# A change to a kernel

A Trainium2 kernel in raw Bass. Each change is traced through the code before it is run; then its result is given, and at the end why.

## The inputs

From the reference program:

~~~python
D_MODEL = 1024
BATCH = 1
SEQ = 512
DEPTH = 2
GRID_W = 64
CTX_LEN = 256
HEAD_DIM = 64
MIX_W = D_MODEL
Q_BLOCK = 128
ROPE_THETA = 10000.0
DIFF_HEADS = MIX_W // 2 // (2 * HEAD_DIM)
DIFF_QK = DIFF_HEADS * 2 * HEAD_DIM
DIFF_V = DIFF_HEADS * 2 * HEAD_DIM
GQA_HEADS = MIX_W // 2 // HEAD_DIM
GQA_KV_HEADS = max(1, GQA_HEADS // 4)
GQA_GROUP = GQA_HEADS // GQA_KV_HEADS
GQA_Q = GQA_HEADS * HEAD_DIM
GQA_KV_W = GQA_KV_HEADS * HEAD_DIM
AB_Q = DIFF_QK + GQA_Q
AB_KV = DIFF_QK + DIFF_V + 2 * GQA_KV_W
AB_OUT = DIFF_V + GQA_Q
WINDOW = 128
WIN_HEADS = MIX_W // 2 // HEAD_DIM
WIN_KV_HEADS = max(1, WIN_HEADS // 4)
WIN_GROUP = WIN_HEADS // WIN_KV_HEADS
WIN_Q = WIN_HEADS * HEAD_DIM
WIN_KV_W = WIN_KV_HEADS * HEAD_DIM
NA_HEADS = MIX_W // 2 // HEAD_DIM
NA_W = NA_HEADS * HEAD_DIM
NA_ROWS_MAX = 8
NA_COLS = 16
CD_Q = WIN_Q + NA_W
CD_KV = 2 * WIN_KV_W + 2 * NA_W
CD_OUT = WIN_Q + NA_W
N_GROUPS = 4
EXPERTS_PER_GROUP = 8
TOP_K_IN_GROUP = 2
MOE_BLOCK = 128
def setup_inputs(seed=0):
    out = dict(first_inputs(seed))
    for name, value in second_inputs(seed + 1).items():
        if name != "x":
            out[name + "_2"] = value
    return out
def setup_inputs(seed=0):
    import zlib
    import numpy as np
    out = dict(_drawn_inputs(seed))
    spreads = {}
    factors = {'mod_b': 3.254,
     'diff_lambda': 5.607,
     'diff_subln_g': 8.0,
     'gqa_qk_g': 24.886,
     'win_sink': 59.336,
     'na_rpb': 64.0,
     'moe_b_group': 28.322,
     'moe_b_router': 21.578,
     'b_alpha_2': 2.874,
     'gla_norm_g_2': 6.053,
     'b_gate_2': 8.0,
     'post_mix_g_2': 3.43,
     'pre_ffn_g_2': 3.343,
     'post_ffn_g_2': 50.572,
     'ff_conv_b_2': 4.932}
    for name, (base, spread) in spreads.items():
        noise = np.random.default_rng([zlib.crc32(name.encode()), seed]).standard_normal(out[name].shape)
        drawn = base * np.exp(spread * noise) if base else spread * noise
        out[name] = jnp.asarray(drawn.astype(out[name].dtype))
    for name, factor in factors.items():
        out[name] = (out[name] * factor).astype(out[name].dtype)
    return out
~~~

## The kernel

This version passes the check below. Parts that the changes do not touch are left out, as marked.

~~~python
from contextlib import ExitStack
import math
import numpy as np
import concourse.bass as bass
from concourse import mybir
F32 = mybir.dt.float32
I32 = mybir.dt.int32
ALU = mybir.AluOpType
ACT = mybir.ActivationFunctionType
AX = mybir.AxisListType
ds = bass.ds
P = 128
D = 1024
C = D // P
LAT, CTX = 512, 256
TOK = LAT + CTX
NLAT, NCTX = LAT // P, CTX // P
NTILE = NLAT + NCTX
DEPTH = 2
HD = 64
# ... lines 21 to 24 left out
NG, EPG = 4, 8
NE = NG * EPG
# ... lines 27 to 33 left out
class Steps:
    def __init__(self, eng, sem):
        self.eng, self.sem, self.n = eng, sem, 0
    def __call__(self, ins):
        self.n += 1
        ins.then_inc(self.sem, 1)
        self.eng.wait_ge(self.sem, self.n)
    def settle(self):
        self.n += 1
        self.eng.sem_inc(self.sem, 1)
        self.eng.wait_ge(self.sem, self.n)
    def restart(self):
        self.eng.sem_clear(self.sem)
        self.n = 0
class Phase:
    POOL = 52
    FIRST = 150
    count = 0
# ... lines 52 to 62 left out
    def sb(self, name, shape, dt=F32):
        return self.stack.enter_context(self.nc.sbuf_tensor(f"{name}_{Phase.count}", shape, dt))
    def ps(self, name, shape, dt=F32):
        return self.stack.enter_context(self.nc.psum_tensor(f"{name}_{Phase.count}", shape, dt))
    def sem(self, name):
        s = self.stack.enter_context(self.nc.semaphore(f"{name}_{Phase.count}", num=self.base + self.used))
# ... lines 69 to 85 left out
def projection_phase(nc, g, l, srcs, qT, kT, V, na_bias, share):
# ... lines 87 to 118 left out
    with Phase(nc) as ph:
# ... lines 120 to 135 left out
        keep = None if first_l else ph.sb("keep", [P, HD])
# ... lines 137 to 150 left out
        row_in = ph.sems("row_in", NTILE)
# ... lines 152 to 188 left out
        def _(sp):
# ... lines 190 to 197 left out
            def load_gate_row(v):
                sp.dma_start(gate[:, v], g["mods"][0, v:v + 1, 5 * D:6 * D].broadcast_to([P, D])).then_inc(gate_in[v], 16)
            def load_piece(j):
                dl, m = j // 6, j % 6
                src = g["mod_w"][dl].rearrange("(p k) n -> p k n", p=P)
                for half in range(2):
                    sp.dma_start(mw[:, j % 2, half * 4:half * 4 + 4], src[:, half * 4:half * 4 + 4, m * D:(m + 1) * D]).then_inc(mw_in[j % 2][half], 16)
# ... lines 205 to 208 left out
            if first_l:
# ... lines 210 to 216 left out
                for s in range(4):
                    sp.dma_start(mod[32 * s:32 * s + 2], mod_b[s:s + 1].broadcast_to([2, NP, 256])).then_inc(bias_in, 16)
# ... lines 219 to 230 left out
            if not first_l:
# ... lines 232 to 234 left out
                for i, x in enumerate((g["ln_g"], g["ln_b"])):
                    sp.dma_start(lrow[:, i], x[0, 1:2, :].broadcast_to([P, D])).then_inc(lrow_in, 16)
# ... lines 237 to 255 left out
            for n in range(N):
                if not first_l and n == 2:
                    sp.wait_ge(var_ready, NTILE)
# ... lines 259 to 272 left out
            if not first_l:
                sp.wait_ge(h_stored, 16 * NTILE)
# ... lines 275 to 285 left out
        def _(pe):
# ... lines 287 to 311 left out
            def turn_cols(dl):
                pe.wait_ge(added, 6 * dl + 2)
                for i in range(4):
                    strip = slice(32 * i, 32 * i + 2)
# ... lines 316 to 361 left out
            pe.wait_ge(movedA, NTILE if first_l else NLAT)
            if not first_l:
                value_tile(NLAT - 1)
            if first_l:
                pe.wait_ge(movedD, NTILE)
# ... lines 367 to 369 left out
            for n in range(N):
# ... lines 371 to 373 left out
                if not first_l and width(n) > LAT:
                    pe.wait_ge(movedA, NTILE)
# ... lines 376 to 399 left out
        def _(act):
            if first_l:
                act.wait_ge(vec_in, 32)
                act.activation(act_vec[:].rearrange("p k v -> p v k"), vec[:], ACT.Silu).then_inc(silu_done, 1)
# ... lines 404 to 436 left out
            if first_l:
# ... lines 438 to 441 left out
                act.wait_ge(movedD, NTILE)
# ... lines 443 to 503 left out
        def _(dve):
# ... lines 505 to 551 left out
            def add_bias(j):
                dve.wait_ge(pieced, j + 1)
                for s in range(4):
                    strip = slice(32 * s, 32 * s + 2)
# ... lines 556 to 562 left out
            if first_l:
# ... lines 564 to 568 left out
                dve.wait_ge(movedA, NTILE)
# ... lines 570 to 612 left out
            for n in range(N + 1):
# ... lines 614 to 626 left out
                for i in flips_after(n) if n < N else ():
                    if i == 0:
                        dve.wait_ge(h_stored, 16 * NTILE)
# ... lines 630 to 632 left out
def attention_phase(nc, g, l, srcs, qT, kT, V, logits, na_bias):
# ... lines 634 to 679 left out
    with Phase(nc) as ph:
# ... lines 681 to 725 left out
        def _(sp):
            ph.clear_other_pool(sp)
            if diff:
                sp.dma_start(r[:, 0:4 * HD],
                             g["diff_lambda"].rearrange("o a b -> o (a b)").broadcast_to([P, 4 * HD])).then_inc(first_in, 16)
                sp.dma_start(sub_g[:], g["diff_subln_g"].broadcast_to([P, P])).then_inc(first_in, 16)
            else:
                for to, k in ((0, 0), (1, 1), (4, 2)):
                    sp.dma_start(band[:, to], g["win_mask"][P:2 * P, tile(k)]).then_inc(first_in, 16)
                sp.dma_start(sink[:], g["win_sink"].broadcast_to([P, 8])).then_inc(first_in, 16)
# ... lines 736 to 740 left out
            sp.dma_start(wr[:, :, 0:NG], g["moe_w_group"][l].rearrange("(p k) n -> p k n", p=P)).then_inc(const_in, 16)
            sp.dma_start(wr[:, :, NG:36], g["moe_w_router"][l].rearrange("(p k) n -> p k n", p=P)).then_inc(const_in, 16)
            sp.dma_start(rb[:, 0:NG], g["moe_b_group"][l:l + 1, :].broadcast_to([P, NG])).then_inc(const_in, 16)
            sp.dma_start(rb[:, NG:36], g["moe_b_router"][l:l + 1, :].broadcast_to([P, NE])).then_inc(const_in, 16)
            for v in range(nv):
                for j, m in enumerate((2, 3, 4)):
                    sp.dma_start(mrow[:, v, j], g["mods"][l, v:v + 1, m * D:(m + 1) * D].broadcast_to([P, D])).then_inc(const_in, 16)
            sp.dma_start(lrow[:, 0], g["ln_g"][l, 0:1, :].broadcast_to([P, D])).then_inc(const_in, 16)
            sp.dma_start(lrow[:, 1], g["ln_b"][l, 0:1, :].broadcast_to([P, D])).then_inc(const_in, 16)
# ... lines 750 to 903 left out
        def _(act):
            def exp(u):
# ... lines 906 to 909 left out
                for b in range(2):
                    e = E[:, u % NB, b]
                    if last_l:
                        w1 = w + 1 if banded(where(u)[1]) else w
# ... lines 914 to 950 left out
            def move_f(n):
                if n:
                    act.wait_ge(routed, n)
                for half in range(2):
                    act.wait_ge(f_turned, 2 * n + half + 1)
                    act.activation(fT[:, half * 4:half * 4 + 4].rearrange("p k n -> p (k n)"), pS[half][:, 1024:1536], ACT.Copy).then_inc(f_moved, 1)
# ... lines 957 to 969 left out
        def _(dve):
# ... lines 971 to 1019 left out
            def subtract(u):
# ... lines 1021 to 1055 left out
            for u in range(U):
                n, p = where(u)
                subtract(u + 1)
# ... lines 1059 to 1082 left out
            for n in range(total):
# ... lines 1084 to 1098 left out
                dve.tensor_scalar(r[:], r[:], mv[:, 0:1], mv[:, 3:4], ALU.subtract, ALU.mult).then_inc(n_ready, 1)
# ... lines 1100 to 1108 left out
            dve.tensor_tensor(logits[:, 0:total, :], pO[:, 0:36 * total].rearrange("p (t n) -> p t n", n=36),
                              rb[:].rearrange("p (o n) -> p o n", o=1).broadcast_to([P, total, 36]), ALU.add)
def layer_norm_rows(dve, step, r, f, bn, mv, lrow, var_ready, root_ready, n):
# ... lines 1112 to 1116 left out
    step(dve.tensor_scalar(f[:], r[:], mv[:, 0:1], mv[:, 3:4], ALU.subtract, ALU.mult))
    step(dve.tensor_tensor(f[:], f[:], lrow[:, 0], ALU.mult))
BIG = 1 << 20
# ... lines 1120 to 1125 stand in the diff
def units(nt):
    return NE + 2 * nt * P // UNIT
def loads_before(l, i):
    b = i % SLOTS
    return l * len(range(b, NE, SLOTS)) + i // SLOTS
# ... lines 1131 to 1134 left out
        self.room, self.at = room, W13 + W2
    def sb(self, ph, name, shape):
        n = math.prod(shape[1:])
        if self.at + n > self.room.shape[1]:
            return ph.sb(name, shape)
        x = self.room[:, self.at:self.at + n]
        self.at += n
        if len(shape) == 3:
            return x.rearrange("p (a b) -> p a b", a=shape[1])
        return x.rearrange("p (a b c) -> p a b c", a=shape[1], b=shape[2]) if len(shape) == 4 else x
def load_gate(sp, g, l, i, e):
    b = i % SLOTS
    for j, name in enumerate(("moe_w1", "moe_w3")):
        sp.dma_start(slot_of(g, "w13", b)[:, j], g[name][l, ds(e, 1)].rearrange("a (p k) n -> p (a k) n", p=P)).then_inc(g["w13_in"][b], 16)
def load_down(sp, g, l, i, e):
    b = i % SLOTS
    sp.dma_start(slot_of(g, "w2", b)[:], g["moe_w2"][l, ds(e, 1)].rearrange("a (p k) n -> p (a k) n", p=P)).then_inc(g["w2_in"][b], 16)
def routing_phase(nc, g, l, nt, logits, share, gather_at, scatter_at, unit_end, rest):
    T = nt * P
    NU = units(nt)
    with Phase(nc) as ph:
        x = rest.sb(ph, "x", [P, nt, NE])
        ohg = ph.sb("ohg", [P, nt, NG])
        oh = rest.sb(ph, "oh", [P, 2, nt, NE])
        both = rest.sb(ph, "both", [P, nt, NE])
# ... lines 1160 to 1166 stand in the diff
        item = ph.sb("item", [P, 2, nt])
# ... lines 1168 to 1194 stand in the diff
        order = ph.sem("order")
        block = ph.block()
        counts = pR[0:NE].rearrange("p a n -> p (a n)")[:, nt * NE:(nt + 1) * NE + 1]
        @block.gpsimd
        def _(pool):
            step = Steps(pool, order_p)
# ... lines 1201 to 1223 stand in the diff
            act.activation(m[:, :, 4:8], m[:, :, 4:8], ACT.Exp).then_inc(exp_out, 1)
            act.wait_ge(exp_in, 2)
            act.activation(m[:, :, 9:10], m[:, :, 9:10], ACT.Exp).then_inc(exp_out, 1)
        @block.tensor
        def _(pe):
# ... lines 1229 to 1233 left out
            last.then_inc(ranked, 1)
            pe.wait_ge(listed, 1)
            pe.matmul(pL[:].rearrange("p a n -> p (a n)"), ones[0:NE, :], listing[:, 0:2].rearrange("p a n -> p (a n)"), start=True, stop=True).then_inc(placed, 1)
# ... lines 1237 to 1246 stand in the diff
            dve.wait_ge(const_in, 64)
            gl = logits[:, 0:nt, 0:NG]
            el = logits[:, 0:nt, NG:36]
            def wide(ap, n):
                return ap.broadcast_to([P, nt, n])
            def row(ap, n):
                return ap.rearrange("p (o n) -> p o n", o=1).broadcast_to([P, nt, n])
            def first_max(src, n, m_at, out):
                step(dve.tensor_reduce(m[:, :, m_at:m_at + 1], src, AX.X, ALU.max))
                step(dve.tensor_tensor(tmp[:, :, 0:n], src, wide(m[:, :, m_at:m_at + 1], n), ALU.is_equal))
                step(dve.tensor_tensor(tmp[:, :, 0:n], tmp[:, :, 0:n], row(down[:, 0:n], n), ALU.mult))
# ... lines 1258 to 1263 stand in the diff
            step(dve.tensor_scalar(iota_i[:], iota_i[:], 5, None, ALU.arith_shift_right))
            dve.tensor_copy(strip[:], iota_i[:, P:P + 1])
            step(dve.tensor_copy(place_of[:], iota_i[:, 0:P]))
            dve.scalar_tensor_tensor(out=place_of[:], in0=place_of[:], scalar=-float(UNIT), in1=count[:], op0=ALU.mult, op1=ALU.add)
            first_max(gl, NG, 0, ohg[:])
            dve.tensor_tensor(m[:, :, 4:8], gl, wide(m[:, :, 0:1], NG), ALU.subtract).then_inc(exp_in, 1)
            step(dve.tensor_scalar(ohg[:], ohg[:], -1.0, -NEG, ALU.add, ALU.mult))
            for e in range(NG):
                last = dve.tensor_tensor(x[:, :, e * EPG:(e + 1) * EPG], el[:, :, e * EPG:(e + 1) * EPG],
                                         wide(ohg[:, :, e:e + 1], EPG), ALU.add)
# ... lines 1274 to 1282 left out
            dve.tensor_tensor(m[:, :, 9:10], m[:, :, 2:3], m[:, :, 1:2], ALU.subtract).then_inc(exp_in, 1)
            dve.wait_ge(exp_out, 1)
            step(dve.tensor_reduce(m[:, :, 10:11], m[:, :, 4:8], AX.X, ALU.add))
            dve.wait_ge(exp_out, 2)
            step(dve.tensor_scalar(m[:, :, 11:12], m[:, :, 9:10], 1.0, None, ALU.add))
            step(dve.tensor_tensor(m[:, :, 10:11], m[:, :, 10:11], m[:, :, 11:12], ALU.mult))
# ... lines 1289 to 1295 stand in the diff
            dve.tensor_reduce(by_count[:], above[:], AX.X, ALU.add)
            step(dve.tensor_scalar(need[:], need[:], 31.0 / 64, MAGIC, ALU.add, ALU.add))
            step(dve.tensor_scalar(need[:], need[:], MAGIC, None, ALU.subtract))
            dve.tensor_scalar(listing[:, 0], rank_at[:], by_count[:], need[:], ALU.is_equal, ALU.mult)
            dve.tensor_scalar(listing[:, 1], rank_at[:], by_count[:], token[0:NE, 0:1], ALU.is_equal, ALU.mult).then_inc(listed, 1)
            dve.tensor_scalar(above[:], rank_at[:], by_count[:], None, ALU.is_equal)
# ... lines 1302 to 1310 left out
            step(dve.tensor_tensor(first[:], end[:], sequence[:, 0], ALU.subtract))
# ... lines 1312 to 1314 left out
            dve.tensor_copy(unit_end[:, 0:NE], end[:])
            dve.tensor_copy(unit_end[:, NE + 1:2 * NE + 1], sequence[:, 1])
            step(dve.tensor_scalar(odd[:], end[:, NE - 1:NE], 1.0, None, ALU.add))
            step(dve.tensor_copy(unit_end[:, NE:NE + 1], odd[:]))
            step(dve.tensor_scalar(unit_end[:, NE:NE + 1], unit_end[:, NE:NE + 1], 1, None, ALU.arith_shift_right))
            dve.tensor_scalar(unit_end[:, NE - 1:NE], unit_end[:, NE:NE + 1], 1, None, ALU.arith_shift_left)
            dve.wait_ge(spread, 1)
            step(dve.tensor_copy(first[:], pF[:]))
            for k in range(2):
                last = dve.tensor_tensor(vals[:, k, :, 0, 0:NE], oh[:, k], row(first[:], NE), ALU.mult)
            step(last)
            for k in range(2):
                last = dve.tensor_reduce(own[:, k].rearrange("p (t o) -> p t o", o=1), vals[:, k, :, 0, 0:NE], AX.X, ALU.add)
            step(last)
            step(dve.tensor_copy(integer[:], rank[:]))
            step(dve.tensor_scalar(integer[:], integer[:], 5, None, ALU.arith_shift_right))
# ... lines 1331 to 1355 stand in the diff
    NU = units(nt)
    XW = YW = D // STRIPS
    w13_in, w2_in = g["w13_in"], g["w2_in"]
    with Phase(nc) as ph:
        at_x = ph.sb("at_x", [P, 2], I32)
# ... lines 1361 to 1368 stand in the diff
        pY = ph.ps("pY", [P, 512])
        x_turned, hidden, silu, gated, h_turned, multiplied, y_moved, order = (
            ph.sem(n) for n in ("x_turned", "hidden", "silu", "gated", "h_turned", "multiplied", "y_moved", "order"))
# ... lines 1372 to 1388 stand in the diff
                sp.wait_ge(hidden, done)
                load_gate(sp, g, l, i, e)
                sp.wait_ge(multiplied, done)
                load_down(sp, g, l, i, e)
        @block.gpsimd
        def _(pool):
            last_row, last_out = pool.to_reg(STRIPS * T - 1), pool.to_reg(2 * STRIPS * T - 1)
            step = Steps(pool, order)
            x_rows = g["f"][0:T, :].rearrange("t (s n) -> (t s) n", s=STRIPS)
            y_rows = g["y"][0:2 * T, :].rearrange("t (s n) -> (t s) n", s=STRIPS)
            def gather(u, b):
                step(pool.tensor_copy(at_x[:, b:b + 1], gather_at[:, ds(u, 1)]))
                pool.indirect_dma_start(out=xg[:, b], out_offset=None, in_=x_rows,
                                        in_offset=bass.IndirectOffsetOnAxis(ap=at_x[:, b:b + 1], axis=0),
                                        bounds_check=last_row, oob_is_err=False).then_inc(x_in[b], 16)
            def scatter(b):
                pool.indirect_dma_start(out=y_rows, out_offset=bass.IndirectOffsetOnAxis(ap=at_y[:, b:b + 1], axis=0),
                                        in_=y[:, b], in_offset=None, bounds_check=last_out, oob_is_err=False).then_inc(y_out[b], 16)
# ... lines 1407 to 1409 left out
            step(pool.memset(at_y[:], BIG))
            step(pool.memset(y[:], 0.0))
            for b in range(2):
                scatter(b)
# ... lines 1414 to 1421 stand in the diff
                    pool.wait_ge(y_out[b], 16 * (p + 1))
# ... lines 1423 to 1428 stand in the diff
        @block.tensor
        def _(pe):
            start = 0
            for i in range(NE):
                b = i % SLOTS
                end = end_of(pe, i)
                pe.wait_ge(w13_in[b], 32 * (loads_before(l, i) + 1))
                with pe.Fori(start, end) as u:
                    pe.wait_ge(x_turned, u + 1)
                    for k in range(C):
                        for s in range(STRIPS):
                            last = pe.matmul(pH[strip(s), 0:2 * P].rearrange("p (j n) -> p j n", j=2), xT[:, k, :],
# ... lines 1441 to 1448 stand in the diff
                    last.then_inc(multiplied, 1)
                start = end
        @block.scalar
        def _(act):
            n = pairs_of(act)
            with act.Fori(0, n) as p:
# ... lines 1455 to 1461 stand in the diff
        @block.vector
        def _(dve):
            def turn_x(p, b):
                dve.wait_ge(x_in[b], 16 * (p + 1))
                dve.transpose(xT[:], xg[:, b].rearrange("p (c k) -> p k c", k=C)).then_inc(x_turned, 1)
            turn_x(0, 0)
            n = pairs_of(dve)
# ... lines 1469 to 1478 stand in the diff
NCH = LAT // GCH
GLA_Q, GLA_V, GLA_A = 256, 512, 16
# ... lines 1481 to 1483 left out
def combine_turn_phase(nc, g, l, share, gain, hT, rc):
    with Phase(nc) as ph:
# ... lines 1486 to 1493 left out
        pT = [ph.ps(f"pT{i}", [P, 1024]) for i in range(2)]
        gate_in, lrow_in, gcol_in, eps_set, order, squared = (ph.sem(n) for n in ("gate_in", "lrow_in", "gcol_in", "eps_set", "order", "squared"))
        row_in = ph.sems("row_in", NLAT)
        pV = [ph.ps(f"pV{i}", [P, 512]) for i in range(2)]
# ... lines 1498 to 1502 left out
        def tile(t):
            return slice(t * P, (t + 1) * P)
        @block.sync
        def _(sp):
            ph.clear_other_pool(sp)
            for t in range(NLAT):
                for j, src in enumerate((g["y"][tile(t), :], g["y"][tile(t + NLAT), :], g["h_mid"][tile(t), :])):
                    sp.dma_start(y[:, t, j], src).then_inc(row_in[t], 16)
                if t == 0:
                    sp.dma_start(gate[:], g["mods"][l, 0:1, 5 * D:6 * D].broadcast_to([P, D])).then_inc(gate_in, 16)
                if t == 2:
                    load_weights(sp, g, 0)
                if t == 1:
                    for i, x in enumerate((g["ln_g"], g["ln_b"])):
                        sp.dma_start(lrow[:, i], x[l, 1:2, :].broadcast_to([P, D])).then_inc(lrow_in, 16)
# ... lines 1518 to 1527 left out
            sp.dma_start(rc["count"][:], g["count"][:, 0:32]).then_inc(small_in, 16)
            sp.dma_start(rc["token"][:], g["token"]).then_inc(small_in, 16)
            sp.dma_start(rc["pos"][:], g["positions_2"].broadcast_to([P, LAT])).then_inc(small_in, 16)
# ... lines 1531 to 1653 left out
        step(dve.scalar_tensor_tensor(out=ang[:], in0=cos[:], scalar=-c, in1=ang[:], op0=ALU.mult, op1=ALU.add))
# ... lines 1655 to 1660 left out
ROPE_JOB, GATE_JOB, MIX_JOB = 6, 15, 24
RING = 2
def load_weights(sp, g, j):
    slot = g["ring"][:, j % RING]
# ... lines 1665 to 1667 left out
    elif j < MIX_JOB:
        i, part = (j - GATE_JOB) // 3, (j - GATE_JOB) % 3
        if part < 2:
            src = g["w_gate_2"][0].rearrange(by_row, p=P)[:, :, i * D + part * 512:i * D + part * 512 + 512]
        else:
            slot = slot.rearrange("p k n -> p (k n)").rearrange("p (k n) -> p k n", n=D)
# ... lines 1674 to 1677 left out
    sp.dma_start(slot, src).then_inc(g["ring_in"][j % RING], 16)
def loads_of(j):
    return 16 * (j // RING + 1)
def recurrent_phase(nc, g, hT, yT, cos, sin, rc):
    BLK = 32
    SHORT = 6 * 2 * BLK
    with Phase(nc) as ph:
        wa, wu, ba, ones, gn, cw, count, token, pos, inv, gv = (
# ... lines 1686 to 1698 left out
        S = ph.sb("S", [P, NLAT - 1, GH, P])
        part, red = ph.sb("part", [P, 2, 6, 64]), ph.sb("red", [P, P])
# ... lines 1701 to 1915 left out
        def _(dve):
            step = Steps(dve, order)
            def assemble(t):
# ... lines 1919 to 1927 left out
                dve.tensor_reduce(red[:].rearrange("p (b n o) -> p b n o", b=2, o=1), part[:].rearrange("p b s n -> p b n s"), AX.X, ALU.add).then_inc(reduced, 1)
# ... lines 1929 to 2000 left out
            dve.tensor_tensor(blocks(ki, P), x[:, :, P - 1:P].broadcast_to([P, 2 * NLAT, P]), x, ALU.subtract).then_inc(rel, 1)
            for i, w in enumerate(LEVELS):
# ... lines 2003 to 2005 left out
                dve.tensor_tensor(a[:, :, w:2 * w], x[:, :, w:2 * w], pivot, ALU.subtract).then_inc(rel, 1)
# ... lines 2007 to 2098 left out
def merge_phase(nc, g, hT, yT, QK, dv, merged, mask, bias):
    H, S3 = 4, 3
    DSC = 128.0 ** -0.5
    NU = H * NLAT
    def segments(t):
        out, at = [], 0
# ... lines 2105 to 2116 left out
    with Phase(nc) as ph:
# ... lines 2118 to 2131 left out
        def last_output(j):
            i, part = (j - GATE_JOB) // 3, (j - GATE_JOB) % 3
# ... lines 2134 to 2289 left out
def feed_forward_phase(nc, g, merged, hT):
# ... lines 2291 to 2293 left out
    with Phase(nc) as ph:
# ... lines 2295 to 2306 left out
        const_in, x_in, conv_in, eps_set, order, order_a = (ph.sem(n) for n in ("const_in", "x_in", "conv_in", "eps_set", "order", "order_a"))
# ... lines 2308 to 2318 left out
        def _(sp):
# ... lines 2320 to 2323 left out
            def load_down(m):
                f = 2 * (m % NP)
                sp.dma_start(wd[:, m % SLOTS_D], g["w_ff_down_2"][0].rearrange("(k p) n -> p k n", p=P)[:, f:f + 2, :]).then_inc(wd_in[m % SLOTS_D], 16)
            for t in range(NLAT):
                sp.dma_start(x[:, t], g["h"][tile(t), :]).then_inc(x_in, 16)
            sp.dma_start(grow[:, 0], g["post_mix_g_2"].broadcast_to([P, D])).then_inc(const_in, 16)
            sp.dma_start(grow[:, 1], g["post_ffn_g_2"].broadcast_to([P, D])).then_inc(const_in, 16)
# ... lines 2331 to 2351 left out
        def _(pe):
# ... lines 2353 to 2394 left out
            for f in range(2):
                up(f, slice(3 * P, LAT)).then_inc(raised[f], 1)
            for f in range(2, NF):
# ... lines 2398 to 2400 left out
                up(f, slice(0, LAT)).then_inc(raised[f % 2], 1)
# ... lines 2402 to 2455 left out
        def _(dve):
# ... lines 2457 to 2464 left out
            for t in range(NLAT):
                if t == 0:
                    dve.wait_ge(x_in, 16 * NLAT)
# ... lines 2468 to 2489 left out
            for t, b in enumerate((2, 3, 0, 1)):
# ... lines 2491 to 2495 left out
def program(nc, g):
    Phase.count = 0
# ... lines 2498 to 2505 left out
    with ExitStack() as whole:
# ... lines 2507 to 2509 left out
        g["w13_in"], g["w2_in"] = ([whole.enter_context(nc.semaphore(f"{n}{b}")) for b in range(SLOTS)] for n in ("w13_in", "w2_in"))
# ... lines 2511 to 2513 left out
        shares, share = [whole.enter_context(nc.sbuf_tensor(f"share{l}", [P, NTILE, 2], F32)) for l in range(DEPTH)], None
        for l in range(DEPTH):
            nt = NTILE if l < DEPTH - 1 else NLAT
            with ExitStack() as layer:
                def keep(name, shape, dt=F32, stack=layer):
                    return stack.enter_context(nc.sbuf_tensor(f"{name}{l}", shape, dt))
                nq = TOK if l < DEPTH - 1 else LAT
                parts = [(C, nq), (6, TOK), (NTILE, 640)]
                room = keep("room", [P, sum(a * b for a, b in parts)])
                g["w13"] = [room[:, 0:W13].rearrange("p (j k n) -> p j k n", j=2, k=C)]
                g["w2"] = [room[:, W13:W13 + W2].rearrange("p (k n) -> p k n", n=D)]
                logits = keep("logits", [P, NTILE, 36])
                before, share = share, shares[l]
                with ExitStack() as mixer:
                    at = [sum(a * b for a, b in parts[:i]) for i in range(4)]
                    qT, kT, V = (room[:, at[i]:at[i + 1]].rearrange("p (a b) -> p a b", a=parts[i][0]) for i in range(3))
                    bias = keep("na_bias", [P, 8, 14, HD], stack=mixer) if l == 1 else None
                    projection_phase(nc, g, l, srcs, qT, kT, V, bias, before)
                    attention_phase(nc, g, l, srcs, qT, kT, V, logits, bias)
                with ExitStack() as experts:
                    gather_at = keep("gather_at", [P, units(NTILE) + 3], I32, experts)
                    scatter_at = keep("scatter_at", [P, units(NTILE)], I32, experts)
                    unit_end = keep("unit_end", [P, 2 * NE + 1], I32, experts)
                    for n, s in (("w13", [P, 2, C, DE]), ("w2", [P, DE // P, D])):
                        g[n] += [keep(f"{n}_{b}", s, stack=experts) for b in range(1, EARLY[n])]
                    routing_phase(nc, g, l, nt, logits, share, gather_at, scatter_at, unit_end, Rest(room))
                    g["w2"] += [keep(f"w2_{b}", [P, DE // P, D], stack=experts) for b in range(EARLY["w2"], SLOTS)]
                    expert_phase(nc, g, l, nt, gather_at, scatter_at, unit_end, Rest(room))
                srcs = (g["h"][0:LAT, :], g["h"][LAT:TOK, :])
        with ExitStack() as mix:
            def keep2(name, shape, stack=mix):
                return stack.enter_context(nc.sbuf_tensor(name, shape, F32))
            hT, merged = keep2("hT", [P, C, LAT]), keep2("merged", [P, C, LAT])
            g["ring"] = keep2("ring", [P, RING, C, 512])
            with ExitStack() as branches:
                yT = keep2("yT", [P, 12, LAT], branches)
                cos, sin = keep2("cos2", [P, LAT], branches), keep2("sin2", [P, LAT], branches)
                with ExitStack() as decays:
                    rc = {n: decays.enter_context(nc.sbuf_tensor(f"rc_{n}", s, d)) for n, s, d in (
                        ("wa", [P, C, 32], F32), ("wu", [P, 2, P], F32), ("ba", [P, 2], F32), ("ones", [P, P], F32), ("gn", [P, 1], F32),
                        ("count", [P, 32], F32), ("token", [P, NTILE], F32), ("pos", [P, LAT], I32), ("inv", [P, 1], F32),
                        ("cw", [P, 3, 4], F32), ("gv", [P, NLAT, 512], F32))}
                    combine_turn_phase(nc, g, DEPTH - 1, share, g["pre_mix_g_2"], hT, rc)
                    recurrent_phase(nc, g, hT, yT, cos, sin, rc)
# ... lines 2558 to 2560 left out
                rope_phase(nc, g, hT, QK, dv, cos, sin, mask, gate_bias)
                merge_phase(nc, g, hT, yT, QK, dv, merged, mask, gate_bias)
            feed_forward_phase(nc, g, merged, hT)
def constants():
# ... lines 2565 to 2579 left out
    for name, fn in (("cos", np.cos), ("sin", np.sin)):
        k[name] = np.ascontiguousarray(np.tile(fn(ang).T, (4, 1)).astype(f))
# ... lines 2582 to 2592 left out
    k["count"] = np.tile(np.arange(P, dtype=f), (P, 1))
    k["token"] = (np.arange(NTILE)[None, :] * P + np.arange(P)[:, None]).astype(f)
    k["inv_freq"] = np.tile((f(10000.0) ** (-np.arange(0, 128, 2, dtype=f) / f(128))).astype(f), 2)[:, None].copy()
    return k
def kernel(**inputs):
# ... lines 2598 to 2601 left out
    for name, a in list(inputs.items()) + list(constants().items()):
# ... lines 2603 to 2609 left out
~~~

## The check

Each version is built for the chip and then run in the instruction-level simulator with its race detector on. The run must end, and the outputs must be finite and agree with the reference within bounds. A version can fail by a data race, a semaphore race, a deadlock, NaN or inf, wrong values, a read of memory that it has not written, or a refusal by the build. The simulator fills memory that was never written with NaN and refuses most reads of bytes that still belong to an earlier tile. The race detector takes semaphore waits and drains, with what follows from them, as order. Queue order serves between TensorE's matmuls and transposes, except in the row-tile case below; on another engine it does not order a compute instruction's write after an earlier compute instruction's read, whatever the distance. It also counts as data races, when nothing orders them, two engines on one PSUM bank and 32-partition quadrant, reads included; two matmuls from different row tiles of one tiling mode into one bank and quadrant; and two Pool instructions in which different Q7 cores both read or both write the same 16 partitions, the cores being counted from each operand's start partition. A wait on an engine's compute instruction covers its earlier compute instructions. Most reads of SBUF or PSUM bytes last written under another tensor's name are refused, padding included.

## Change 1, to the kernel above

~~~diff
--- before.py
+++ after.py
@@ -1120,6 +1120,7 @@
 UNIT = 32
 STRIPS = P // UNIT
 SLOTS = 4
+LATER = 2
 EARLY = {"w13": 4, "w2": 3}
 W13, W2 = 2 * C * DE, DE // P * D
 MAGIC = 1.5 * 2 ** 23
@@ -1160,7 +1161,7 @@
         upto = rest.sb(ph, "upto", [P, nt + 1, NE])
         tmp = rest.sb(ph, "tmp", [P, nt, NE])
         tmp2 = rest.sb(ph, "tmp2", [P, 2, nt, NE])
-        vals = ph.sb("vals", [P, 2, nt, 3, NU])
+        vals = ph.sb("vals", [P, 2, nt, 2, NU])
         m = ph.sb("m", [P, nt, 12])
         rank = ph.sb("rank", [P, 2, nt])
         place = ph.sb("place", [P, 2, nt])
@@ -1168,27 +1169,29 @@
         own = ph.sb("own", [P, 2, nt])
         whole = ph.sb("whole", [P, 2, nt])
         integer = ph.sb("integer", [P, 2, nt], I32)
-        slot = ph.sb("slot", [P, 2, P])
-        count, token = ph.sb("count", [P, P]), ph.sb("token", [P, NTILE])
-        place_of = ph.sb("place_of", [P, P])
+        slot = ph.sb("slot", [P, 2 * nt, P])
+        row_of = ph.sb("row_of", [P, 2, nt])
+        count, token = rest.sb(ph, "count", [P, P]), ph.sb("token", [P, NTILE])
+        place_of = rest.sb(ph, "place_of", [P, P])
         strip = ph.sb("strip", [P, 1])
-        down = ph.sb("down", [P, P])
+        down = rest.sb(ph, "down", [P, P])
         ones, earlier = ph.sb("ones", [P, P]), ph.sb("earlier", [P, P])
         iota_i = ph.sb("iota_i", [P, P + 1], I32)
         tie, key = ph.sb("tie", [NE, NE + 1]), ph.sb("key", [NE, NE + 1])
         rank_at = ph.sb("rank_at", [NE, NE])
         above = ph.sb("above", [NE, NE])
         by_count, need, begin = ph.sb("by_count", [NE, 1]), ph.sb("need", [NE, 1]), ph.sb("begin", [NE, 1])
+        group = ph.sb("group", [NE, NE + 1])
         listing = ph.sb("listing", [NE, 3, NE])
         sequence = ph.sb("sequence", [P, 2, NE])
         end = ph.sb("end", [P, NE])
         odd = ph.sb("odd", [P, 1])
         first = ph.sb("first", [P, NE])
-        table = ph.sb("table", [P, 3, NU])
+        table = rest.sb(ph, "table", [P, 3, NU])
         pR = ph.ps("pR", [P, nt + 2, NE])
         pL = ph.ps("pL", [P, 2, NE])
         pF = ph.ps("pF", [P, NE])
-        pV = ph.ps("pV", [P, 3 * NU])
+        pV = ph.ps("pV", [P, 2 * NU])
         const_in, exp_in, exp_out, used, ranked, slotted, slot_used = (
             ph.sem(n) for n in ("const_in", "exp_in", "exp_out", "used", "ranked", "slotted", "slot_used"))
         tabled, listed, placed, begun, spread, order_p = (ph.sem(n) for n in ("tabled", "listed", "placed", "begun", "spread", "order_p"))
@@ -1201,23 +1204,32 @@
             pool.wait_ge(const_in, 64)
             pool.tensor_copy(key[:, 0:NE], count[0:NE, 0:NE])
             step(pool.tensor_copy(key[:, NE:NE + 1], token[0:NE, 0:1]))
-            step(pool.tensor_scalar(tie[:], key[:], -1.0, float(SLOTS), ALU.mult, ALU.add))
-            step(pool.tensor_scalar(tie[:], tie[:], 0.0, 2.0 ** 17, ALU.max, ALU.mult))
+            step(pool.tensor_scalar(tie[:], key[:], float(EPG), None, ALU.is_ge))
+            for e in range(2, NG):
+                step(pool.tensor_scalar(group[:], key[:], float(e * EPG), None, ALU.is_ge))
+                step(pool.tensor_tensor(tie[:], tie[:], group[:], ALU.add))
+            step(pool.tensor_scalar(group[:], tie[:], float(EPG), None, ALU.mult))
+            step(pool.tensor_tensor(group[:], key[:], group[:], ALU.subtract))
+            step(pool.tensor_scalar(group[:], group[:], 0.0, None, ALU.is_equal))
+            step(pool.tensor_scalar(tie[:], tie[:], -(2.0 ** 17), SLOTS * 2.0 ** 17, ALU.mult, ALU.add))
+            step(pool.tensor_tensor(tie[:], tie[:], group[:], ALU.mult))
             pool.tensor_tensor(tie[:], tie[:], key[:], ALU.subtract)
             step(pool.tensor_copy(rank_at[:], count[0:NE, 0:NE]))
             n = (NE - SLOTS) // 4
             quarters = rank_at[:, SLOTS:SLOTS + 4 * n].rearrange("p (j q) -> p q j", q=4)
-            for q, (sign, first_rank) in enumerate(((-1.0, 2 * n - 1), (1.0, 2 * n), (1.0, 0), (1.0, 3 * n))):
-                pool.tensor_scalar(quarters[:, q], count[0:NE, 0:n], sign, float(SLOTS + first_rank), ALU.mult, ALU.add).then_inc(tabled, 1)
+            for q, (sign, first_rank) in enumerate(((1.0, 0), (1.0, 2 * n), (-1.0, 2 * n - 1), (1.0, 3 * n))):
+                for w0, w1, j0 in ((0, LATER, n - LATER), (LATER, n, 0)):
+                    pool.tensor_scalar(quarters[:, q, w0:w1], count[0:NE, 0:w1 - w0], sign, float(SLOTS + first_rank + sign * j0),
+                                       ALU.mult, ALU.add).then_inc(tabled, 1)
         @block.sync
         def _(sp):
             ph.clear_other_pool(sp)
             for dst, src in ((count, "count"), (token, "token"), (ones, "ones"), (earlier, "earlier")):
                 sp.dma_start(dst[:], g[src]).then_inc(const_in, 16)
-            for e in range(1, SLOTS):
-                load_gate(sp, g, l, e, e)
-                if e < EARLY["w2"]:
-                    load_down(sp, g, l, e, e)
+            for i in range(1, SLOTS):
+                load_gate(sp, g, l, i, i * EPG)
+                if i < EARLY["w2"]:
+                    load_down(sp, g, l, i, i * EPG)
         @block.scalar
         def _(act):
             act.wait_ge(exp_in, 1)
@@ -1237,10 +1249,9 @@
             pe.wait_ge(begun, 1)
             pe.matmul(pF[:], ones[0:NE, :], listing[:, 2], start=True, stop=True).then_inc(spread, 1)
             for i in range(2 * nt):
-                k, t = i % 2, i // 2
-                pe.wait_ge(slotted, i + 1)
-                pe.matmul(pV[:, :], slot[:, k, :], vals[:, k, t].rearrange("p a w -> p (a w)"),
-                          start=(i == 0), stop=(i == 2 * nt - 1)).then_inc(slot_used, 1)
+                pe.wait_ge(slotted, i // 4 + 1)
+                last = pe.matmul(pV[:, :], slot[:, i, :], vals[:, i // nt, i % nt].rearrange("p a w -> p (a w)"), start=(i == 0), stop=(i == 2 * nt - 1))
+            last.then_inc(slot_used, 1)
         @block.vector
         def _(dve):
             step = Steps(dve, order)
@@ -1258,6 +1269,8 @@
                 step(dve.tensor_reduce(m[:, :, 8:9], tmp[:, :, 0:n], AX.X, ALU.max))
                 step(dve.tensor_tensor(out, tmp[:, :, 0:n], wide(m[:, :, 8:9], n), ALU.is_equal))
             dve.memset(upto[:, 0], 0.0)
+            for k in range(2):
+                dve.tensor_scalar(row_of[:, k], token[:, 0:nt], float(k * T), None, ALU.add)
             dve.tensor_copy(iota_i[:, 0:P], count[:])
             dve.tensor_copy(iota_i[:, P:P + 1], token[:, 0:1])
             step(dve.tensor_scalar(down[:], count[:], -1.0, float(P), ALU.mult, ALU.add))
@@ -1289,7 +1302,7 @@
             step(dve.reciprocal(share[:, 0:nt, 0:1], m[:, :, 10:11]))
             step(dve.tensor_tensor(share[:, 0:nt, 1:2], share[:, 0:nt, 0:1], m[:, :, 9:10], ALU.mult))
             dve.wait_ge(ranked, 1)
-            dve.wait_ge(tabled, 4)
+            dve.wait_ge(tabled, 8)
             step(dve.scalar_tensor_tensor(out=key[:], in0=counts, scalar=float(NE), in1=tie[:], op0=ALU.mult, op1=ALU.add))
             dve.tensor_scalar(above[:], key[:, 0:NE], key[:, NE:NE + 1], None, ALU.is_gt)
             step(dve.tensor_scalar(need[:], counts[:, NE:NE + 1], 1.0, 1.0 / UNIT, ALU.max, ALU.mult))
@@ -1331,25 +1344,27 @@
             step(dve.tensor_copy(whole[:], integer[:]))
             dve.scalar_tensor_tensor(out=place[:], in0=whole[:], scalar=-float(UNIT), in1=rank[:], op0=ALU.mult, op1=ALU.add)
             step(dve.tensor_tensor(item[:], own[:], whole[:], ALU.add))
-            for i in range(2 * nt):
-                k, t = i % 2, i // 2
-                v = vals[:, k, t]
-                if i >= 2:
-                    dve.wait_ge(slot_used, i - 1)
-                dve.tensor_scalar(slot[:, k, :], place_of[:], place[:, k, t:t + 1], None, ALU.is_equal)
-                step(dve.tensor_scalar(v[:, 1, :], count[:, 0:NU], item[:, k, t:t + 1], None, ALU.is_equal))
-                dve.tensor_scalar(v[:, 0, :], v[:, 1, :], token[:, t:t + 1], None, ALU.mult)
-                dve.tensor_scalar(v[:, 2, :], v[:, 1, :], float(k * T), None, ALU.mult).then_inc(slotted, 1)
+            places, items, rows_at = (x[:].rearrange("p k t -> p (k t)") for x in (place, item, row_of))
+            at = vals[:].rearrange("p k t a w -> p (k t) a w")
+            def each(x, i, n):
+                return x[:, i:i + 4].rearrange("p (a o) -> p a o", o=1).broadcast_to([P, 4, n])
+            def all4(x, n):
+                return x[:, 0:n].rearrange("p (o n) -> p o n", o=1).broadcast_to([P, 4, n])
+            for i in range(0, 2 * nt, 4):
+                dve.tensor_tensor(slot[:, i:i + 4], all4(place_of, P), each(places, i, P), ALU.is_equal)
+                step(dve.tensor_tensor(at[:, i:i + 4, 1], all4(count, NU), each(items, i, NU), ALU.is_equal))
+                dve.tensor_tensor(at[:, i:i + 4, 0], at[:, i:i + 4, 1], each(rows_at, i, NU), ALU.mult).then_inc(slotted, 1)
             step(dve.memset(gather_at[:, NU:NU + 3], BIG))
-            dve.wait_ge(slot_used, 2 * nt)
-            step(dve.tensor_copy(table[:].rearrange("p a w -> p (a w)"), pV[:, :]))
-            dve.tensor_scalar(table[:, 1], table[:, 1], -float(BIG), float(BIG), ALU.mult, ALU.add)
-            step(dve.tensor_tensor(table[:, 2], table[:, 0], table[:, 2], ALU.add))
-            for j in (0, 2):
-                last = dve.scalar_tensor_tensor(out=table[:, j], in0=table[:, j], scalar=float(STRIPS), in1=table[:, 1], op0=ALU.mult, op1=ALU.add)
+            dve.wait_ge(slot_used, 1)
+            step(dve.tensor_copy(table[:, 1:3].rearrange("p a w -> p (a w)"), pV[:, :]))
+            dve.tensor_scalar(table[:, 2], table[:, 2], -float(BIG), float(BIG), ALU.mult, ALU.add)
+            step(dve.tensor_scalar(table[:, 0], table[:, 1], float(T), -float(T), ALU.is_ge, ALU.mult))
+            step(dve.tensor_tensor(table[:, 0], table[:, 0], table[:, 1], ALU.add))
+            for j in range(2):
+                last = dve.scalar_tensor_tensor(out=table[:, j], in0=table[:, j], scalar=float(STRIPS), in1=table[:, 2], op0=ALU.mult, op1=ALU.add)
             step(last)
             dve.tensor_scalar(gather_at[:, 0:NU], table[:, 0], strip[:], None, ALU.add)
-            step(dve.tensor_scalar(scatter_at[:, 0:NU], table[:, 2], strip[:], None, ALU.add))
+            step(dve.tensor_scalar(scatter_at[:, 0:NU], table[:, 1], strip[:], None, ALU.add))
 def expert_phase(nc, g, l, nt, gather_at, scatter_at, unit_end, rest):
     T = nt * P
     HC = DE // P
@@ -1361,8 +1376,8 @@
         at_y = ph.sb("at_y", [P, 2], I32)
         xg = rest.sb(ph, "xg", [P, 2, XW])
         xT = rest.sb(ph, "xT", [P, C, UNIT])
-        hs = ph.sb("hs", [P, P])
-        hh = ph.sb("hh", [P, P])
+        hs = ph.sb("hs", [P, HC, UNIT])
+        hh = ph.sb("hh", [P, HC, UNIT])
         hT = ph.sb("hT", [P, HC, UNIT])
         y = ph.sb("y", [P, 2, YW])
         pH = ph.ps("pH", [P, 512])
@@ -1372,17 +1387,20 @@
         x_in, y_out = ([ph.stack.enter_context(nc.semaphore(f"unit_{n}{b}_{l}", num=Phase.FIRST - 8 + 4 * l + 2 * i + b)) for b in range(2)]
                        for i, n in enumerate(("x_in", "y_out")))
         block = ph.block()
+        half = HC // 2
+        def part(j, h):
+            return pH[:, j * P:(j + 1) * P].rearrange("p (c k) -> p k c", k=HC)[:, h * half:(h + 1) * half]
         def end_of(eng, i):
             return eng.value_load(unit_end[0:1, i:i + 1], min_val=1, max_val=NU)
         def pairs_of(eng):
-            return eng.value_load(unit_end[0:1, NE:NE + 1], min_val=1, max_val=NU // 2)
+            return eng.value_load(unit_end[0:1, NE:NE + 1], min_val=NE // 2, max_val=NU // 2)
         def strip(s):
             return slice(s * UNIT, (s + 1) * UNIT)
         @block.sync
         def _(sp):
             ph.clear_other_pool(sp)
             for i in range(EARLY["w2"], SLOTS):
-                load_down(sp, g, l, i, i)
+                load_down(sp, g, l, i, i * EPG)
             for i in range(SLOTS, NE):
                 e = sp.value_load(unit_end[0:1, NE + 1 + i:NE + 2 + i], min_val=0, max_val=NE - 1)
                 done = end_of(sp, i - SLOTS)
@@ -1414,8 +1432,7 @@
             pool.wait_ge(x_turned, 1)
             gather(2, 0)
             n = pairs_of(pool)
-            with pool.Fori(0, n) as p:
-                step.restart()
+            def pair(p):
                 for b in range(2):
                     pool.wait_ge(x_turned, 2 * p + b + 2)
                     gather(2 * p + b + 3, 1 - b)
@@ -1423,6 +1440,12 @@
                     pool.wait_ge(y_moved, 2 * p + b + 1)
                     step(pool.tensor_copy(at_y[:, b:b + 1], scatter_at[:, ds(2 * p + b, 1)]))
                     scatter(b)
+            with pool.Fori(0, n - 1) as p:
+                step.restart()
+                pair(p)
+            pool.drain()
+            step.restart()
+            pair(n - 1)
             for b in range(2):
                 pool.wait_ge(y_out[b], 16 * (n + 1))
                 pool.wait_ge(x_in[b], 16 * (n + 2 - b))
@@ -1441,8 +1464,9 @@
                                              slot_of(g, "w13", b)[:, :, k, s * P:(s + 1) * P], start=(k == 0), stop=(k == C - 1))
                     last.then_inc(hidden, 1)
                     pe.wait_ge(w2_in[b], 16 * (loads_before(l, i) + 1))
-                    pe.wait_ge(h_turned, u + 1)
                     for k in range(HC):
+                        if k % half == 0:
+                            pe.wait_ge(h_turned, 2 * u + k // half + 1)
                         for s in range(STRIPS):
                             last = pe.matmul(pY[strip(s), 0:YW], hT[:, k, :], slot_of(g, "w2", b)[:, k, s * YW:(s + 1) * YW],
                                              start=(k == 0), stop=(k == HC - 1))
@@ -1455,7 +1479,8 @@
                 for b in range(2):
                     u = 2 * p + b
                     act.wait_ge(hidden, u + 1)
-                    act.activation(hs[:], pH[:, 0:P], ACT.Silu).then_inc(silu, 1)
+                    for h in range(2):
+                        act.activation(hs[:, h * half:(h + 1) * half], part(0, h), ACT.Silu).then_inc(silu, 1)
                     act.wait_ge(y_out[b], 16 * (p + 1))
                     act.wait_ge(multiplied, u + 1)
                     act.activation(y[:, b], pY[:, 0:YW], ACT.Copy).then_inc(y_moved, 1)
@@ -1469,10 +1494,12 @@
             with dve.Fori(0, n) as p:
                 for b in range(2):
                     u = 2 * p + b
-                    dve.wait_ge(silu, u + 1)
-                    dve.tensor_tensor(hh[:], hs[:], pH[:, P:2 * P], ALU.mult).then_inc(gated, 1)
-                    dve.wait_ge(gated, u + 1)
-                    dve.transpose(hT[:], hh[:].rearrange("p (c k) -> p k c", k=HC)).then_inc(h_turned, 1)
+                    for h in range(2):
+                        these = slice(h * half, (h + 1) * half)
+                        dve.wait_ge(silu, 2 * u + h + 1)
+                        dve.tensor_tensor(hh[:, these], hs[:, these], part(1, h), ALU.mult).then_inc(gated, 1)
+                        dve.wait_ge(gated, 2 * u + h + 1)
+                        dve.transpose(hT[:, these], hh[:, these]).then_inc(h_turned, 1)
                     turn_x(p + b, 1 - b)
 EPS2 = 1e-6
 GH, GCH = 4, 16
~~~

### Trace

1. The diff, hunk by hunk.
- `LATER = 2` is added.
- `vals` drops from 3 to 2 planes. `slot` becomes `[P, 2*nt, P]`, and `row_of` and `group` are new. `count`, `place_of`, `down` and `table` move into `rest`. `pV` shrinks to `2*NU`.
- Pool: a new `tie` recipe, and a new `rank_at` in 8 pieces on `tabled`.
- Sync: early experts become `i * EPG`.
- PE: one `slotted` wait per 4 matmuls and a single `slot_used`.
- DVE: `row_of` is written, `wait_ge(tabled, 8)`, batched `slot`/`vals` compares, new table arithmetic.
- Expert phase: `hs` and `hh` become 3-D and `part(j, h)` views `pH`. `pairs_of` gets a higher minimum. The Pool loop peels its last pair. `silu`, `gated` and `h_turned` count two per unit.

2. Space. Layer 0 has nt = 6 and NU = 32 + 2*6*128/32 = 80. `room` holds 8*768 + 6*768 + 6*640 = 14592 floats. The slots use DE = 512 (four strips of P), so 8192 + 4096 = 12288, leaving 2304. The printed rest tensors `x`, `oh`, `both`, `upto`, `tmp` and `tmp2` use 192+384+192+224+192+384 = 1568. The moved ones add 3*128 + 240 = 624, total 2192, which fits. Outside the room, `slot` grows 5120 bytes and `vals` shrinks 3840, while the moves free 2496, so layer 0 falls. In layer 1 (nt = 4, NU = 64) only 256 floats are left, and `sb` falls back to `ph.sb`. There `slot` grows 3072 bytes and `vals` shrinks 2048, beside a room 8192 bytes smaller than layer 0's. No refusal for space follows.

3. Are the moved tensors read before they are written? `count` is filled by DMA and both readers wait `const_in` 64. `down` and `place_of` are written by DVE before use. `table[:, 1:3]` comes from the `pV` copy, and `table[:, 0]` from the stepped `tensor_scalar` before its read. In layer 0 they start past offset 12288 + 1568, clear of weight slot 0. Closed.

4. The `tie` recipe. For e = 0..31 the sum of `is_ge` 8, 16, 24 gives e // 8, and `group` becomes 1 at 0, 8, 16, 24. `tie` is then (4 - e//8) * 2^17 there and 0 elsewhere, less the key. Counts times 32 reach at most 768*32 = 24576, below 2^17, so ranks 0 to 3 are experts 0, 8, 16, 24. These match `load_gate(sp, g, l, i, i * EPG)` and the later `load_down`. The slot 0 load at i = 0 is in lines left out, and expert 0 stays first. Each dependent Pool operation except the last subtraction is stepped, and the step after that one covers it.

5. `rank_at`. With n = 7 the windows are [0:2] with j0 = 5 and [2:7] with j0 = 0. Quarter 0 holds ranks 4+{5,6,0..4}, quarter 1 holds 4+14.., quarter 2 descends from 4+13 to 4+7, quarter 3 holds 4+21... All 28 ranks appear once. Four quarters times two increments give 8, matching `wait_ge(tabled, 8)`.

6. Batched placement. 2*nt is 12 or 8, both divisible by 4. PE trip i uses `vals[:, i // nt, i % nt]`, and `at` flattens `(k t)` the same way, as do `places` and `rows_at`. For i = 0, 5, 11 the PE waits `slotted` 1, 2, 3, and DVE produces 3 in all. `slot[:, i:i+4]` is fresh on each trip, so the dropped per-matmul waits guarded nothing that remains. The increment sits on the multiply, after the stepped compare, so all three writes are covered. `last.then_inc(slot_used, 1)` meets the wait for 1.

7. Table values. Plane 1 is the token plus k*T, plane 2 the occupancy. The gather row is plane 1 minus T where it is at least T. An empty place has occupancy 0, so BIG is added to both. `table[:, 2]` is written without a step, but two stepped instructions follow before its read. Plane 1 is overwritten in place only after the stepped reads of it. Closed.

8. Pool's peeled pair. `need` comes from a count of at least 1, so each expert has at least one unit and n >= 16. The loop runs p = 0..n-2, then the pair n - 1. The largest gather index is 2(n-1)+1+3 = 2n+2, at most NU+2, inside the NU+3 columns. `pool.drain()` precedes the second `step.restart()`, and every earlier `order` wait is Pool's own and already met. Closed.

9. Shapes in the expert phase. HC = 4 and half = 2. `part(j, h)` takes 128 columns as (c 32)(k 4), giving `[P, 2, 32]`, equal to `hs[:, these]`. The transposes take 32-element blocks as before, and `tensor_tensor` has one PSUM input. Legal.

10. Semaphore counts. At u = 0: `silu` 1, 2; `gated` 1, 2; `h_turned` 1, 2. PE waits `h_turned` 2u+1 at k = 0 and 2u+2 at k = 2. At u = 5 the waits are 11 and 12. The counts agree, so no deadlock arises.

11. Reuse across units. PE overwrites `pH` for u+1 only after `x_turned` u+2, which DVE raises in `turn_x` after its unit-u work; that work waited `silu` 2u+2. ACT's rewrite of `hs` waits `hidden` u+2, behind the same chain. DVE's rewrite of `hT` waits on silu after `hidden` u+2, behind PE's unit-u matmuls. Closed.

12. Inside one unit, can ACT and DVE be on `pH` together? ACT issues, with no wait between them:
`for h in range(2): act.activation(hs[:, h * half:(h + 1) * half], part(0, h), ACT.Silu).then_inc(silu, 1)`.
DVE runs `dve.wait_ge(silu, 2 * u + h + 1)` and then reads `part(1, h)`. At u = 0, h = 0 it waits for 1, which only ACT's h = 0 instruction raises. DVE then reads `pH` columns 128:256 while ACT's h = 1 instruction reads columns 0:128. `pH` is `[P, 512]` fp32, 2048 bytes, one bank, on all four quadrants.

13. Does anything order those two reads? ACT's second read waits only for `hidden` 1, already met, and on nothing from DVE. DVE's first read waits for `silu` 1, not 2, and its wait for 2 comes after. They are unordered. The Trainium skill's PSUM page says ScalarE and VectorE reads on one bank and quadrant collide even at disjoint columns, and the check counts reads. The former code waited for the only `silu` increment of the unit, after ACT's single read of `pH`. The split removes that order.

14. PE's early start: `pY` matmuls at k = 0, 1 run while DVE reads `pH`. `pY` is another full-bank tensor, so no conflict arises. ACT reads `pY` only after `multiplied` u+1.

15. Weighing. Routing, placement, the peeled loop and space close. One fault remains: in the first unit of layer 0, ACT's second Silu read and DVE's first multiply read share `pH`'s bank with no order between them, and each later unit repeats it. No other fault was found ahead of it. The forecast is a data race reported as a PSUM bank conflict.

Verdict before the run: it fails with a data race (chance of passing: 4 in 100).

### Result

The version failed with a data race.

~~~text
PsumBankConflict: PSUM bank conflict (core 0): DVE READ(pH_4) and the earlier Activation READ(pH_4) both use PSUM bank 0, partitions 0-31, and nothing orders them: the earlier instruction is Activation instruction #352 and engine DVE is only synchronized with Activation instructions through #351.
Prior Instruction I-8144 : ACT Activation out=[dt.float32@hs_4_set+64:[[128, 128], [1, 64]]] in=[dt.float32@pH_4_set+2:[[512, 128], [1, 2], [4, 32]], 0, 1, 0] func=ActivationFunctionType.Silu  update:S[silu_4]++1
Current Instruction I-8187 : DVE TensorTensor wait:S[silu_4]>=R[DVE_tmp_8184] out=[dt.float32@hh_4_set:[[128, 128], [1, 64]]] in=[dt.float32@hs_4_set:[[128, 128], [1, 64]], dt.float32@pH_4_set+128:[[512, 128], [1, 2], [4, 32]]] op=AluOpType.mult  update:S[gated_4]++1
~~~

## Trying a fix

Steps 12 and 13 found it: DVE I-8187 is the h = 0 multiply, Activation #352 (I-8144) the h = 1 Silu (`pH_4_set+2`), and #351 the h = 0 Silu that DVE waited for. DVE can wait for both; a second bank would need split matmuls.

~~~diff
--- before.py
+++ after.py
@@ -1495,7 +1495,7 @@
                 for b in range(2):
                     u = 2 * p + b
+                    dve.wait_ge(silu, 2 * u + 2)
                     for h in range(2):
                         these = slice(h * half, (h + 1) * half)
-                        dve.wait_ge(silu, 2 * u + h + 1)
                         dve.tensor_tensor(hh[:, these], hs[:, these], part(1, h), ALU.mult).then_inc(gated, 1)
                         dve.wait_ge(gated, 2 * u + h + 1)
~~~

Waiting for 2u+2 puts both Silu reads of `pH` before either multiply. ACT raises both counts after `hidden` alone, so no cycle arises, and the next unit's increments stay behind `x_turned`. The halves of `gated` and `h_turned` remain, so PE still receives `hT` in two parts. No space changes. The remaining risk is a hidden fault in the peeled Pool pair or in layer 1's routing, and the trace found none there. Chance of passing: 88 in 100.

The patched version ran through, but was refused by a rule of the check.

~~~text
negative_wait: it waits on a semaphore against a negative constant, or a register that may be negative, for which a chip waits for ever: leave such a wait out: ['Pool_tmp_12706', 'Pool_tmp_5615']
~~~

### A second try, on top of the first

The first fault is gone; the run got through, and a second fault that the race hid now shows. The message names two Pool registers, most likely one per layer. In the peeled `pair(n - 1)`, Pool's printed waits come to 2n and 2n+1 on `x_turned`, 16n on `y_out`, and 2n-1 and 2n on `y_moved`. Only `pool.wait_ge(y_moved, 2 * p + b + 1)` at b = 0 keeps a negative constant. The rule evidently does not credit the loaded minimum of 16. Peeling with p = n - 1 set it off; inside the loop the count is 2p+1. A repair needs a count without that constant: in the last pair alone, b = 0 waits for 2n too. Unit 2n-1 was gathered in pair n-2, so nothing it needs lies behind that wait.

~~~diff
--- before.py
+++ after.py
@@ -1433,10 +1433,10 @@
             gather(2, 0)
             n = pairs_of(pool)
-            def pair(p):
+            def pair(p, ahead=0):
                 for b in range(2):
                     pool.wait_ge(x_turned, 2 * p + b + 2)
                     gather(2 * p + b + 3, 1 - b)
                     pool.wait_ge(y_out[b], 16 * (p + 1))
-                    pool.wait_ge(y_moved, 2 * p + b + 1)
+                    pool.wait_ge(y_moved, 2 * p + max(b, ahead) + 1)
                     step(pool.tensor_copy(at_y[:, b:b + 1], scatter_at[:, ds(2 * p + b, 1)]))
                     scatter(b)
@@ -1446,5 +1446,5 @@
             pool.drain()
             step.restart()
-            pair(n - 1)
+            pair(n - 1, 1)
             for b in range(2):
                 pool.wait_ge(y_out[b], 16 * (n + 1))
~~~

The peeled pair then waits for 2n on `y_moved` twice, the form that b = 1 already had without being named. No cycle arises: ACT's copy of unit 2n-1 needs `y_out[1]` at 16n, met by the first scatter and pairs 0 to n-2, and its rows come from pair n-2. The loop's counts are unchanged. The risk is that the named registers belong to another wait, but two registers over two layers fit this one. Chance of passing: 88 in 100.

The patched version passed the check.

The run confirms that the bank conflict and the refused wait are gone; the patched version was not run on a chip. The wait for both Silu reads cures the race and gives up overlapping the second Silu with the first multiply. The later patch only satisfies the check, since the refused count is never negative in this program. It adds more order than the program needs: the scatter of unit 2n-2 also waits for unit 2n-1. Peeling `pair(0)` and looping from 1 would be another place, untried.

## Why change 1 failed

The rule that decides the race is bank and 32-partition quadrant, reads included; it stands in the check and in the Trainium skill's PSUM page.

The race hid a second refusal. The check forbids a wait on a register that may be negative, and the count 2n-1 in the peeled pair is such a register when the loaded minimum is not counted. Before the change the loop's p started at 0, so the smallest count was 1. By step 8 n is at least 16, which makes 2n-1 at least 31: this second refusal is the check's caution, and the program would not have waited for ever there.

The bank conflict is a fault on a chip too, where the two reads overlap in time. The PSUM page measured ScalarE-read with VectorE-read on one bank and quadrant raising the collision error and mostly returning wrong data.

The trace in hindsight. The forecast was right, by the right cause: steps 12 and 13 decided it.

Step 15's "One fault remains" is false under the check: it missed what the race hid. Step 8 closed the peeled pair on its indices and its drain, and did not ask how the check would judge the wait count 2n-1 that comes with p = n - 1.

Step 5 is false in "quarter 2 descends from 4+13 to 4+7". With the windows, its values run 12, 11, then 17 down to 13; the set is as stated, so its conclusion stands. Step 1 is false in "one `slotted` wait per 4 matmuls": the code waits before every matmul, and four matmuls share one count. Nothing rests on it.

Step 2 rested on left-out `DE`, inferred as 512; step 4 on the left-out load at i = 0.

The patched version keeps the tie recipe, the batched placement and the moved tensors as change 1 wrote them, and it passed with them; no run tested any of these hunks alone.

To carry over. When one PSUM access followed by a semaphore is split into several pieces, each with its own increment, check whether the consumer on another engine that the first piece releases touches the same bank and quadrant as the pieces still to come; disjoint columns and read-only access do not help. When a loop's last trip is peeled, recompute each wait count for the new index: a loaded minimum may not be credited, and a count with a negative constant can be refused.
